# A change to a kernel

A Trainium2 kernel in raw Bass. Each change is traced through the code before it is run; then its result is given, and at the end why.

## The inputs

From the reference program:

~~~python
D_MODEL = 2048
BATCH = 1
SEQ = 256
DEPTH = 1
GRID_W = 64
CTX_LEN = 256
MIX_W = D_MODEL
GDN_W = MIX_W // 2
HYENA_W = MIX_W - GDN_W
GDN_HEADS = 8
GDN_HEAD_DIM = GDN_W // GDN_HEADS
GDN_CONV = 5
GDN_CHUNK = 64
HYENA_CONV = 3
HYENA_EMB = 33
HYENA_FILTER_W = 64
HYENA_DECAY_TARGET = 1e-2
HYENA_FAST_PCT = 0.3
HYENA_SLOW_PCT = 1.5
D_FF = ((8 * D_MODEL // 3 + 255) // 256) * 256
EPS = 1e-6
COL_K = 0
COL_V = COL_K + GDN_W
COL_Q = COL_V + GDN_W
COL_BETA = COL_Q + GDN_W
COL_Z = COL_BETA + 4 * GDN_HEADS
COL_HY = COL_Z + GDN_W
IN_COLS = COL_HY + 3 * HYENA_W
kernel_name = "hybrid_gdn_hyena_prefix_dit_block"
~~~

The reference program's inputs, by name, type and shape:

~~~text
x: float32 [1, 256, 2048]
c: float32 [1, 2048]
ctx: float32 [1, 256, 2048]
c_ctx: float32 [2048]
w_mod: float32 [1, 2048, 12288]
b_mod: float32 [1, 12288]
norm_pre_mix: float32 [1, 2048]
norm_post_mix: float32 [1, 2048]
norm_pre_ffn: float32 [1, 2048]
norm_post_ffn: float32 [1, 2048]
w_in: float32 [1, 2048, 7200]
conv_qkv: float32 [1, 5, 3072]
a_log: float32 [1, 2, 8]
dt_bias: float32 [1, 2, 8]
gdn_norm: float32 [1, 128]
conv_hy: float32 [1, 3, 3072]
conv_hy_b: float32 [1, 3072]
filt_w1: float32 [1, 33, 64]
filt_b1: float32 [1, 64]
filt_freq1: float32 [1, 64]
filt_w2: float32 [1, 64, 64]
filt_b2: float32 [1, 64]
filt_freq2: float32 [1, 64]
filt_w3: float32 [1, 64, 64]
filt_b3: float32 [1, 64]
filt_freq3: float32 [1, 64]
filt_w4: float32 [1, 64, 2048]
hyena_bias: float32 [1, 1024]
w_out: float32 [1, 2048, 2048]
w_gate: float32 [1, 2048, 5632]
w_up: float32 [1, 2048, 5632]
w_down: float32 [1, 5632, 2048]
~~~

## The kernel

This version passes the check below. Parts that the changes do not touch are left out, as marked.

~~~python
from contextlib import ExitStack
import numpy as np
import concourse.bass as bass
from concourse import mybir
F32 = mybir.dt.float32
F32R = mybir.dt.float32r
BF16 = mybir.dt.bfloat16
I32 = mybir.dt.int32
ALU = mybir.AluOpType
ACT = mybir.ActivationFunctionType
P = 128
D = 2048
KT_N = D // P
SEQ = 256
TOK = 512
# ... lines 16 to 29 left out
TILE = 2048
ORDER = ((2, 3, 0, 1), (3, 2, 1, 0))
# ... lines 32 to 34 left out
class Phase:
    def __init__(self, name, n, iters, raw=None, split=None, joined=False, loads=None):
        self.name, self.n, self.iters, self.joined = name, n, iters, joined
        self.loads = loads or [1] * n
        self.raw = raw or [j % RAW_SLOTS for j in range(n)]
        self.split = split or [j % SPLIT_SLOTS for j in range(n)]
class Stream:
    def __init__(self, phases):
        self.phases, base = {p.name: p for p in phases}, 0
        raw, split = [], []
# ... lines 45 to 51 left out
    def tile(self, p, i, j):
        return p.base + p.n * i + j
# ... lines 54 to 66 left out
    def at(self, t):
        p = next(p for p in reversed(list(self.phases.values())) if t >= p.base)
        return p, (t - p.base) // p.n, (t - p.base) % p.n
    def refill(self, p, i, j):
        if isinstance(i, int):
            t = self.tile(p, i, j)
            return [self.at(u) for u in range(t + 1, min(t + 4, self.total)) if self.release[u] == t]
        found = None
        for n in range(p.iters if p.joined else p.iters - 1):
            t = self.tile(p, n, j)
            ahead = [u - t for u in range(t + 1, min(t + 4, self.total)) if self.release[u] == t]
            if found is None:
                found = ahead
            if found != ahead:
                raise ValueError(f"{p.name}: tile {j} is followed by {found} and {ahead}")
        return [(p, i + (j + a) // p.n, (j + a) % p.n) for a in found]
    def landed(self, p, i, j):
        s = p.raw[j]
        before = sum(1 for t in range(p.base) if self.raw[t] == s)
        loads = [n if r == s else 0 for n, r in zip(p.loads, p.raw)]
        return 16 * (before + sum(loads) * i + sum(loads[:j + 1]))
def levels_mask():
    i, j = np.arange(CH)[:, None], np.arange(CH)[None, :]
    return np.stack([((i // (2 * s)) == (j // (2 * s))) & ((i // s) % 2 == 1) & ((j // s) % 2 == 0) for s in LEVELS])
def host_constants():
    f = np.float32
    i, j = np.arange(P)[:, None], np.arange(P)[None, :]
    c = {}
    m = levels_mask()
    pairs = m | m.transpose(0, 2, 1)
    blocks = np.stack([np.where((i // s) % 2 == 0, i >= j, i <= j) for s in LEVELS[1:]])
# ... lines 98 to 104 stand in the diff
    tile = lambda a: a.astype(f).reshape(2, P, SEQ).transpose(1, 0, 2)
    c["c_dft"] = np.stack([tile(C), tile(S), tile(C.T / SEQ), tile(-S.T / SEQ)], axis=1).copy()
    t32 = np.arange(SEQ, dtype=f)
    t01 = (t32 / f(SEQ - 1)).astype(f)
    bands = (EMB - 1) // 2
    freqs = np.linspace(1e-4, bands - 1, bands, dtype=f)
    ang = (f(2.0 * np.pi / SEQ) * t32[:, None] * freqs[None, :]).astype(f)
    z = np.concatenate([t01[:, None], np.cos(ang), -np.sin(ang)], axis=-1).astype(f)
# ... lines 113 to 119 stand in the diff
    ctx = ExitStack()
    with ctx:
        base0 = (nc.sbuf_base + 63) // 64 * 64
        KB = 1024
        def at(name, kb, shape, dt=F32):
            return nc.alloc_sbuf_tensor_at(name, shape, dt, offset=base0 + int(kb * KB))
        def sem(name):
            return ctx.enter_context(nc.semaphore(name))
        hh = at("h_hi", 0, [P, KT_N, TOK], F32R)
        hl = at("h_lo", 32, [P, KT_N, TOK], F32R)
# ... lines 130 to 139 stand in the diff
        modc = at("mod", 128, [P, 2, 96])
        bmod = at("bmod", 128.75, [P, 96])
        taps = at("taps", 129.125, [P, HEADS, 15])
# ... lines 143 to 146 left out
        hv = [at(f"head_vectors{u}", kb, [P, 7 * NCHUNK * 2]) for u, kb in enumerate((131, 205.0625))]
# ... lines 148 to 173 left out
        att, bS, vt = ([at(f"{n}{d}", G0_ + 34 + 2 * q + d, [P, 2, P]) for d in range(2)] for q, n in enumerate(("attn", "S", "v_new")))
# ... lines 175 to 177 left out
        trir = at("triangles", 205.75, [P, 2, P], F32R)
        bMr, bYr, bDTr, bDr = (at(n, G0_ + 1 + 2 * q, [P, NCHUNK, P], F32R)
                               for q, n in ((1, "g_f_hi"), (2, "g_b_lo"), (3, "g_f_lo"), (4, "g_b_hi")))
# ... lines 181 to 201 stand in the diff
        hb0 = at("hy_bias", 36, [1, HY_CH])
        fw = at("filter_w", 40, [P, 3 * FW + 2 * HY_CH])
        ab = at("taps_sum_diff", 48, [P, 2, 2, HY_CH])
# ... lines 205 to 211 stand in the diff
        pp = [[at(f"prod{part}{f}", kb, [P, HY_CH]) for f, kb in enumerate(kbs)]
              for part, kbs in enumerate(((162.0625, 166.0625), (170.0625, 179.0625)))]
        hyt = at("hy_products", 175.0625, [P, 2, 2, SEQ])
# ... lines 215 to 234 left out
        dss = at("down_sumsq", 21.0625, [P, 4, 2])
        rdiag = at("rms_diagonal", 20, [P, 2, P])
        res = at("result", 48, [P, KT_N, SEQ])
# ... lines 238 to 244 stand in the diff
        Fa0 = Phase("ffa0", 4, 1, [2, 0, 1, 2], [0, 2, 1, 0])
        Fa, Fb = Phase("ffa", 4, 5, RAW_OF_4, [1, 0] * 2), Phase("ffb", 4, 16, RAW_OF_4, [1, 0] * 2)
        DN_TILES = FF_T // 4
        DN = Phase("down", 44, 1, split=[1, 0] * 22, loads=[2 if q in (2, 5, 8) else 1 for q in range(DN_TILES)] * 4)
        st = Stream([GA, H0, Hf, H, HT, W0, W, Fa0, Fa, Fb, DN])
        st.plan()
        N_CONST, N_HEAD_CONST = 2, 6
        in_order = lambda a, p, first: (A[a], [first + j for j in range(p.n)], p.n)
# ... lines 253 to 259 left out
        DNK = 11
        kri_d = nc.dram_tensor("k_re_im_spilled", (P, KT_N, SEQ), F32, kind="Internal").ap()
        landed = [sem(f"raw_landed{s}") for s in range(RAW_SLOTS)]
        hi_ready, lo_ready, w_used = sem("w_hi_ready"), sem("w_lo_ready"), sem("w_tile_used")
        head_consts_in = sem("head_consts_in")
        c_in, consts_in, res_in, stored = sem("c_in"), sem("consts_in"), sem("res_in"), sem("stored")
        x_in = [sem(f"x_in{j}") for j in range(4)]
        cs_ready, cs_act, xsq_done, xsum_done, xn_done = sem("c_ready"), sem("c_act"), sem("x_squared"), sem("x_summed"), sem("x_normed")
        xsq_used, xsum_rows = sem("x_sq_used"), sem("x_sum_rows")
        mod_landed = [sem(f"mod_landed{s}") for s in range(len(mraw))]
        lev_in, rates_in, rates_pe, win_ready = sem("lev_in"), sem("window_rates_in"), sem("window_rates_spread"), sem("window_ready")
        mod_used, rows_out, rows_t, mod_cols = sem("mod_tile_used"), sem("mod_rows_out"), sem("mod_rows_t"), sem("mod_cols")
        mpiece_landed, mtile_landed, dpiece_landed = ([sem(f"mod_{n}_landed{s}") for s in range(c)]
                                                      for n, c in (("head", 3), ("out", 2), ("down", 4)))
        first_landed, first_used = [sem(f"mod_first_landed{j}") for j in range(4)], sem("mod_first_used")
        mtile_done, macc_used = sem("mod_late_piece_done"), sem("mod_sum_used")
        scal_ready, hx_ready, h_hi, h_lo = sem("scales_ready"), sem("h_ctx_scaled"), sem("h_hi_ready"), sem("h_lo_ready")
# ... lines 277 to 283 left out
        filt_in, filt_in2, fl_pe, fl_act, fl_dve = (sem("filter_mlp_in"), sem("filter_in"), sem("filter_pe"), sem("filter_act"),
                                                    sem("filter_dve"))
        filt_pad, filt_in_w = sem("filter_rows_padded"), sem("filter_inner_weights_in")
        kri_out, kri_in, dft_in = sem("k_re_im_stored"), sem("k_re_im_back"), sem("dft_back")
# ... lines 288 to 304 left out
        def wait_step(e, s, kind, h, name):
# ... lines 306 to 317 left out
        def w_sp(e, d, h, name):
            wait_step(e, scan_pe[d], "sp", h, name)
# ... lines 320 to 329 left out
        def tile_number(p, i, j):
            return st.tile(p, i, j) - 1
# ... lines 332 to 348 left out
        IDN, TRI, ONES = sq[:, 0], (sq[:, 1], sq[:, 2]), sq[:, 3]
        hvv = [t[:].rearrange("p (t c d) -> p t c d", t=7, c=NCHUNK) for t in hv]
        BETA, HALF_BETA, EG, NEG_BETA_EG, E_REM, E_LAST, BETA_GAP = range(7)
# ... lines 352 to 373 left out
        def split_hi(e, p, i, j):
            e.wait_ge(landed[p.raw[j]], st.landed(p, i, j))
            e.copy(whi[p.split[j]][:], raw[p.raw[j]][:]).then_inc(hi_ready, 1)
        def split_lo(e, p, i, j):
            e.wait_ge(hi_ready, st.tile(p, i, j) + 1)
            e.tensor_tensor(wlo[p.split[j]][:], raw[p.raw[j]][:], whi[p.split[j]][:].bitcast(F32),
                            ALU.subtract).then_inc(lo_ready, 1)
        def refill(e, split, p, i, j):
            e.wait_ge(w_used, st.tile(p, i, j) + 1)
            for u in st.refill(p, i, j):
                split(e, *u)
        def tile_done(e, p, i, j):
            e.wait_ge(w_used, st.tile(p, i, j) + 1)
        def tile_ready(e, p, i, j):
            e.wait_ge(hi_ready, st.tile(p, i, j) + 1)
            e.wait_ge(lo_ready, st.tile(p, i, j) + 1)
# ... lines 390 to 510 left out
        def uh_pe(pe, h, taps):
            pe.wait_ge(taps_done, taps)
            for t in range(2):
# ... lines 514 to 522 stand in the diff
            for k in range(k0, k1):
                last = mm3(pe, b[:, :n], p.split[j], k, hh[:, k, :n], hl[:, k, :n], k == 0, k == KT_N - 1)
            if k1 == KT_N:
                last.then_inc(w_used, 1)
        def filter_mlp_pe(pe, l):
            if l:
                pe.wait_ge(fl_act, l)
                pe.wait_ge(filt_in_w, 16 * 2)
            else:
                pe.wait_ge(filt_in, 16 * 3)
            w, x = (fw[0:FW, l * FW:(l + 1) * FW], fm[0:FW, 0]) if l else (fw[0:EMB, 0:FW], fm[0:EMB, 3])
            pe.matmul(G[3][0:FW, 0:SEQ], w, x, start=True, stop=True).then_inc(fl_pe, 1)
        def filter_taps_pe(pe, s):
            t, n = s // 4, s % 4
            if s == 0:
                pe.wait_ge(fl_act, 3)
# ... lines 539 to 544 left out
        def filter_dft_pe(pe, q, t):
            part, f, n = q // 4, (q // 2) % 2, q % 2
            if t == 0:
                if q == 0:
                    pe.wait_ge(fl_dve, 12)
                if q >= 3:
                    pe.wait_ge(fl_act, q + 1)
# ... lines 552 to 579 left out
        def first_out_piece(pe, j, q):
# ... lines 581 to 591 left out
            if q == 3:
                last.then_inc(w_used, 1)
        def gates_pe(pe, slot):
# ... lines 595 to 599 left out
            elif slot == 3:
# ... lines 601 to 603 left out
                pe.matmul(G[2][:, 0:64], ONES, gt[:, :, :], start=True, stop=True).then_inc(gates_t, 1)
# ... lines 605 to 658 left out
        def _(pe):
            def chunk(m, *between):
                for j in range(4):
                    t = 4 * m + j
                    s = MOD_SLOT[t]
# ... lines 664 to 674 stand in the diff
            def rows_to_columns(m):
                pe.wait_ge(rows_out, m + 1)
                if m:
                    pe.wait_ge(mod_cols, m)
                for b in range(4):
                    last = pe.matmul(G[1][:, b * 2:(b + 1) * 2], rows[:, b * P:(b + 1) * P], sel[:], start=True, stop=True)
                last.then_inc(rows_t, 1)
            def gates_part(k0, k1):
                if k0 == 0:
                    tile_ready(pe, GA, 0, 0)
                for k in range(k0, k1):
                    pe.wait_ge(h_lo, k + 1)
                    last = mm3(pe, G[2][:, :TOK], GA.split[0], k, hh[:, k, :], hl[:, k, :], k == 0, k == KT_N - 1)
                return last
# ... lines 689 to 695 stand in the diff
                pe.matmul(G[2][:, :], ONES, rr[:, 2], start=True, stop=True).then_inc(xsum_done, 1)
            def mlp(l):
                filter_mlp_pe(pe, l)
            def taps_(s0, s1):
                for s in range(s0, s1):
                    filter_taps_pe(pe, s)
            def spectrum(n):
                filter_dft_pe(pe, n // 2, n % 2)
            def first_chunk(j):
                pe.wait_ge(first_landed[j], 16)
                for kk in range(4):
# ... lines 707 to 746 stand in the diff
            last.then_inc(rows_t, 1)
            head_pe(pe, Hf, 0, 0, 0, 0)
            for i in range(H.iters):
# ... lines 750 to 752 left out
            def out_tile(j):
# ... lines 754 to 757 left out
                last.then_inc(w_used, 1)
                sum_squares(j + 1, (j + 1) % 2, False)
            def sum_squares(m, u, first, last=False):
                pe.wait_ge(wo_sq, m + 1)
                pe.matmul(G[0][:, :SEQ], ONES, osq[:, u], start=first, stop=last).then_inc(wo_sum, 1)
# ... lines 763 to 777 left out
            for k in range(KT_N):
                pe.wait_ge(s2_sq, k // 4 + 1 if k < 12 else k - 8)
                pe.matmul(G[3][:, :SEQ], ONES, xsq2[:, k % 8], start=(k == 0), stop=(k == KT_N - 1)).then_inc(s2_sum, 1)
# ... lines 781 to 785 left out
            def ff_tiles(p, i, m0, j0=0):
                for j in range(j0, 4):
# ... lines 788 to 792 left out
                    last.then_inc(w_used, 1)
            tile_ready(pe, Fa0, 0, 1)
            pe.wait_ge(ff_act, 1)
            for k in range(KT_N):
                pe.wait_ge(h2_lo, k + 1)
                for j in range(2):
                    last = mm_pair(pe, O[j], Fa0.split[j], k, h2[:, k], h2h[:, k], k == 0, k == KT_N - 1)
                    if k == KT_N - 1:
                        last.then_inc(w_used, 1)
# ... lines 802 to 806 left out
            for i in range(DN.iters):
                for j in range(DN.n):
# ... lines 809 to 823 left out
                    last.then_inc(w_used, 1)
# ... lines 825 to 885 left out
        def scan_act_(act, h, u, step):
# ... lines 887 to 893 left out
            for d in BOTH:
                w_sp(act, d, h, f"z{n}")
                if n < 3:
                    act.activation(vs[d][:], F[d][:, at_chunk(0)], ACT.Copy,
                                   scale=hvv[u][:, E_REM, ORDER[d][n], d:d + 1]).then_inc(scan_act[d], 1)
                if n >= 2:
                    act.copy(vt[d][:, 1], F[d][:, at_chunk(0)]).then_inc(scan_act[d], 1)
        def uh_act(act, h):
            act.wait_ge(uh_t, h + 1)
            act.copy(utok[:, :, bass.ds(h * P, P)], OO[:, 2 * P:4 * P].rearrange("p (t n) -> p t n", t=2)).then_inc(uh_out, 1)
        def filter_sin(act, l):
            act.wait_ge(fl_dve, l + 1)
            act.activation(fm[0:FW, 0], fm[0:FW, 1], ACT.Sin).then_inc(fl_act, 1)
        def filter_evac(act, q):
            part, f, n = q // 4, (q // 2) % 2, q % 2
            act.wait_ge(fl_pe, 12 + q)
            act.copy(kri_f[part][:, f, 2 * n:2 * n + 2], G[3 + q % 3][:, :].rearrange("p (c n) -> p c n", c=2)).then_inc(fl_act, 1)
        @block.scalar
        def _(act):
            act.dma_start(fw[0:EMB, 0:FW], A["filt_w1"]).then_inc(filt_in, 16)
# ... lines 914 to 931 stand in the diff
                if m:
                    act.wait_ge(rows_t, m)
                act.copy(rows[:], mod_bank(m)[:, :]).then_inc(rows_out, 1)
            def h_part(i):
                act.wait_ge(scal_ready, i + 1)
                for k in range(4 * i, 4 * i + 4):
                    act.activation(xc[:, k, 0:SEQ], xc[:, k, 0:SEQ], ACT.Identity, bias=modc[:, 0, k:k + 1],
                                   scale=scal[:, 0, 0, k:k + 1])
                act.drain()
                for k in range(4 * i, 4 * i + 4):
                    act.wait_ge(hx_ready, k + 1)
# ... lines 943 to 981 stand in the diff
            act.activation(gb[32:48, 0], G[2][32:48, :TOK], ACT.Identity, bias=small[32:48, 1:2])
            act.activation(small[32:48, 4:5], small[32:48, 0:1], ACT.Exp)
            act.drain()
            act.activation(gb[32:48, 1], gb[32:48, 0], ACT.Abs)
            act.drain()
            act.activation(gb[32:48, 1], gb[32:48, 1], ACT.Exp, scale=-1.0)
            act.drain()
            act.activation(gb[32:48, 1], gb[32:48, 1], ACT.Ln, bias=1.0).then_inc(gates_act, 1)
            def evac_qkv(p, i, j, h, t, middle):
                tile_done(act, p, i, j)
                if t:
                    act.wait_ge(taps_done, taps_count(h - 1, t - 1))
# ... lines 994 to 1000 stand in the diff
            def evac_z(p, i, j, h):
                tile_done(act, p, i, j)
                wait_count(act, zs_done, h)
                act.copy(zbuf[:], O[p.split[j]][:, :SEQ]).then_inc(evac, 1)
            def z_tanh_(p, i, j, h):
                act.wait_ge(evac, tile_number(p, i, j) + 1)
                w_ov(act, h - 1, "mix")
                act.activation(zs[:], zbuf[:], ACT.Tanh, scale=0.5).then_inc(z_tanh, 1)
            def evac_hy(p, i, j, taps_before, dst, middle, bias):
# ... lines 1010 to 1013 left out
                act.activation(dst, o, ACT.Identity, scale=middle, bias=bias).then_inc(evac, 1)
            def conv_tanh(h, t):
# ... lines 1016 to 1018 left out
                act.activation(th[:, 0:n], silu[t][:], ACT.Tanh, scale=0.5).then_inc(tanh_st, 1)
            def gates_act2():
                act.wait_ge(gates_dve, 4)
                act.activation(tabs[:, 4:6], tabs[:, 4:6], ACT.Exp)
# ... lines 1023 to 1038 stand in the diff
                def rp():
                    if not (isinstance(g, int) and g == 0):
                        act.wait_ge(w_used, st.tile(p, i, j0))
                        split_hi(act, p, i, j0 + 1)
                def mc():
                    act.drain()
                    act.copy(mct[:].unsqueeze(1), taps[:, bass.ds(g + 1, 1), 2:15:5])
                    act.copy(hmct[:, 0:3].unsqueeze(1), hytaps[:, bass.ds(g, 1), 1:9:3])
# ... lines 1047 to 1074 left out
            def tail_act():
# ... lines 1076 to 1103 left out
                def mh_(h0, h1):
                    w_ov(act, h1 - 1, "mix")
                    tile_done(act, HT, 0, HT.n - 1)
                    act.copy(mh[:, h0:h1], mixf[:, h0:h1]).then_inc(mix_hi, 1)
                def yh(c):
                    tile_done(act, HT, 0, HT.n - 1)
                    act.wait_ge(hy_y, c + 1)
                    act.copy(mh[:, 8 + 2 * c:10 + 2 * c], x0[:, 2 * c:2 * c + 2]).then_inc(y_hi, 1)
                act.wait_ge(w_used, st.tile(HT, 0, 0))
# ... lines 1113 to 1122 left out
            act.wait_ge(kri_out, 32)
# ... lines 1124 to 1128 left out
            def out_act(p, j, m):
# ... lines 1130 to 1133 left out
                act.activation(osq[:, j % 2], O[j % 2][:, :SEQ], ACT.Square).then_inc(wo_sq, 1)
                act.sem_inc(wo_free, 1)
            def root_guess(summed, sums):
                act.wait_ge(summed, KT_N)
                act.activation(r2[:, 0], sums[:, :SEQ], ACT.Ln, bias=small[:, 9:10], scale=1.0 / D).then_inc(r_ln, 1)
                act.drain()
                act.activation(r2[:, 0], r2[:, 0], ACT.Exp, scale=-0.5).then_inc(r_exp, 1)
            def out_last(j):
# ... lines 1142 to 1144 left out
                act.activation(osq[:, j], O[j][:, :SEQ], ACT.Square).then_inc(wo_sq, 1)
# ... lines 1146 to 1153 left out
            def res_squares(k0, k1):
                act.wait_ge(post1, k1)
                if k1 > 8:
                    act.wait_ge(s2_sum, k1 - 8)
                act.activation(xsq2[:, k0 % 8:(k1 - 1) % 8 + 1], xres[:, k0:k1], ACT.Square).then_inc(s2_sq, 1)
# ... lines 1159 to 1184 left out
            def ff_act_(p, i, m0):
                for u in range(2):
# ... lines 1187 to 1189 left out
                    act.copy(gs[:, u], gate[:, SEQ:]).then_inc(ff_half, 1)
# ... lines 1191 to 1194 left out
                    act.copy(uh[:, u], up[:, SEQ:]).then_inc(ff_half, 1)
                    refill(act, split_hi, p, i, 2 * u + 1)
                    act.wait_ge(ff_act, m + 3)
                    act.copy(fhi[:, bass.ds(m, 1), :], fa[:, u:u + 1]).then_inc(ff_hi, 1)
# ... lines 1199 to 1203 left out
            for i in range(DN.iters):
                for j in range(DN.n):
                    n, q = DN_GROUP(i, j)
                    refill(act, split_hi, DN, i, j)
                    if q == DN_TILES - 1:
                        for t in range(2):
# ... lines 1210 to 1212 left out
                            act.activation(dsq[:, t], b[:, :], ACT.Square, accum_out=dss[:, n, t:t + 1]).then_inc(dn_sq, 1)
# ... lines 1214 to 1217 left out
        mulv, addv, subv = ALU.mult, ALU.add, ALU.subtract
# ... lines 1219 to 1394 left out
        def _(v):
# ... lines 1396 to 1409 left out
            def mod_columns(m):
                c0 = 4 * (m // 2) + 16 * (m % 2)
                v.wait_ge(rows_t, m + 1)
                v.tensor_tensor(modc[:, :, c0:c0 + 4], G[1][:, 0:8].rearrange("p (b q) -> p q b", q=2),
                                bmod[:, c0:c0 + 4].unsqueeze(1).broadcast_to([P, 2, 4]), addv).then_inc(mod_cols, 1)
            def h_scales(i):
                v.drain()
                for s_ in range(2):
                    last = v.scalar_tensor_tensor(out=scal[:, s_, 0, 4 * i:4 * i + 4], in0=modc[:, s_, 16 + 4 * i:20 + 4 * i],
                                                  scalar=1.0, in1=vec[:, 0, 4 * i:4 * i + 4], op0=addv, op1=mulv)
                last.then_inc(scal_ready, 1)
                v.drain()
                for k in range(4 * i, 4 * i + 4):
                    v.tensor_scalar(xc[:, k, SEQ:TOK], xc[:, k, SEQ:TOK], scal[:, 1, 0, k:k + 1], modc[:, 1, k:k + 1],
                                    mulv, addv).then_inc(hx_ready, 1)
            def h_rest(i):
                for k in range(4 * i, 4 * i + 4):
                    v.wait_ge(h_hi, k + 1)
                    v.tensor_tensor(hl[:, k], xc[:, k], hh[:, k].bitcast(F32), subv).then_inc(h_lo, 1)
# ... lines 1429 to 1434 left out
            mod_columns(0)
            v.wait_ge(xsum_done, 1)
            v.tensor_scalar(rr[:, 1], G[2][:, :], 1.0 / D, EPS, mulv, addv)
# ... lines 1438 to 1464 stand in the diff
            v.tensor_scalar(gb[0:16, 0], gb[0:16, 0], 0.5, 0.5, mulv, addv)
            v.scalar_tensor_tensor(out=gb[32:48, 1], in0=gb[32:48, 0], scalar=0.0, in1=gb[32:48, 1], op0=ALU.max, op1=addv)
            v.drain()
            v.tensor_scalar(gb[32:48, 0], gb[32:48, 1], small[32:48, 4:5], -1.0, mulv, mulv).then_inc(gates_dve, 1)
# ... lines 1469 to 1471 left out
            def conv_qkv(p, i, j, t, taps_):
                v.wait_ge(evac, tile_number(p, i, j) + 1)
                n = silu[t].shape[1]
                conv(v, silu[t][:], pre[:, 0:n], lambda q: taps_[:, 5 * t + q:5 * t + q + 1], KW).then_inc(taps_done, 1)
# ... lines 1476 to 1490 left out
            def gates_dve2(slot):
# ... lines 1492 to 1507 left out
                elif slot == 5:
# ... lines 1509 to 1511 left out
                    v.tensor_scalar(tabs[:, HALF_BETA], tabs[:, BETA], 0.5, None, mulv)
                    v.tensor_tensor(tabs[:, BETA_GAP, :, 0:HEADS], tabs[:, BETA, :, 0:HEADS], tabs[:, BETA, :, HEADS:], subv)
                    v.memset(tabs[:, BETA_GAP, :, HEADS:], 0.0)
# ... lines 1515 to 1521 stand in the diff
                    conv_silu(0, t)
                    if t == 0:
                        gates_dve2(5)
                v.wait_ge(lev_in, 16)
                v.wait_ge(rows_t, 9)
                v.tensor_tensor(modc[:, 0, 48:52], G[4][:, 0:8:2], bmod[:, 48:52], addv)
            def head_dve(p, i, j0, g, u):
                def re(t):
                    refill(v, split_lo, p, i, j0 + t)
                def rp():
                    if not (isinstance(g, int) and g == 0):
                        v.wait_ge(w_used, st.tile(p, i, j0))
# ... lines 1534 to 1569 left out
            def tail_dve():
# ... lines 1571 to 1613 left out
                v.wait_ge(w_used, st.tile(HT, 0, 0))
# ... lines 1615 to 1628 left out
            v.wait_ge(kri_out, 32)
# ... lines 1630 to 1638 left out
            def split_half(s):
                p, i, j = third_ff
                v.wait_ge(hi_ready, st.tile(p, i, j) + 1)
# ... lines 1642 to 1670 left out
            def h2_rms(k0, k1):
                v.wait_ge(h2_s, k0 // 4 + 1)
                v.tensor_tensor(h2f[:, k0:k1], h2f[:, k0:k1], mid(r2[:, 0], k1 - k0), mulv).then_inc(h2_f, k1 - k0)
# ... lines 1674 to 1686 left out
            split_half(1).then_inc(lo_ready, 1)
# ... lines 1688 to 1743 left out
        def _(g):
# ... lines 1745 to 1753 left out
            g.dma_start(fw[0:FW, FW:2 * FW], A["filt_w2"]).then_inc(filt_in_w, 16)
            g.dma_start(fw[0:FW, 2 * FW:3 * FW], A["filt_w3"]).then_inc(filt_in_w, 16)
            g.dma_start(vec[:], A["norms_t"]).then_inc(consts_in, 16)
            g.dma_start(bmod[:], A["b_mod_t"]).then_inc(consts_in, 16)
            g.wait_ge(lo_ready, 1)
            g.wait_ge(mod_used, 32)
            g.dma_start(small[32:48, 0:1], A["a_log_t"]).then_inc(head_consts_in, 16)
            g.dma_start(small[32:48, 1:2], A["dt_bias_t"]).then_inc(head_consts_in, 16)
            g.dma_start(taps[:], A["conv_qkv_t"]).then_inc(head_consts_in, 16)
            g.dma_start(hytaps[:], A["conv_hy_t"]).then_inc(head_consts_in, 16)
# ... lines 1764 to 1774 stand in the diff
                head_load(2 * i + 2, 0)
            w_ov(g, HEADS - 1, "mix")
            by_pairs = A["w_mod_t"].rearrange("(c g) p (h f) -> g h p c f", g=4, h=2)
# ... lines 1778 to 1789 left out
        def _(sp):
            def load(p, i, j):
                n = st.free(st.raw, p, i, j)
                if n is not None:
                    sp.wait_ge(lo_ready, n)
                if p is DN:
                    n, q = DN_GROUP(i, j)
                    rows_ = A["w_down_t"].rearrange("(g n b) p f -> g p n b f", n=4, b=4)[n]
                    to = raw[p.raw[j]][:].rearrange("p (n k f) -> p n k f", n=4, k=4)
                    k0 = 4 * q
                    while k0 < 4 * q + 4:
                        k1 = min(4 * q + 4, k0 // DNK * DNK + DNK)
                        sp.dma_start(to[:, :, k0 - 4 * q:k1 - 4 * q],
                                     rows_[:, :, k0 // DNK, k0 % DNK * P:(k0 % DNK + k1 - k0) * P].rearrange("p n (k f) -> p n k f", f=P))\
                            .then_inc(landed[p.raw[j]], 16)
                        k0 = k1
                    return
                    return
                a, first, step = src[p.name]
                sp.dma_start(raw[p.raw[j]][:], a[step * i + first[j]]).then_inc(landed[p.raw[j]], 16)
            def stream(p):
                if p.iters <= 2:
                    for i in range(p.iters):
                        for j in range(p.n):
                            if p is HT and j == 4:
                                sp.wait_ge(macc_used, HEADS - 1)
                                sp.dma_start(dft[:], A["c_dft"]).then_inc(dft_in, 16)
                                tile_done(sp, H, 2, 7)
                                sp.wait_ge(kri_out, 32)
                                sp.dma_start(kri, kri_d).then_inc(kri_in, 16)
                            if p is W and j == 2:
                                sp.wait_ge(hy_b, 4)
                            if p is Fa0 and j == 2:
                                tile_done(sp, HT, 0, HT.n - 1)
                                sp.wait_ge(hy_p, 8)
                                sp.dma_start(xres[:], A["xres_t"]).then_inc(res_in, 16)
                            load(p, i, j)
                else:
                    with sp.Fori(0, p.iters) as i:
                        for j in range(p.n):
                            load(p, i, j)
            def mod_load(t):
                s = MOD_SLOT[t]
# ... lines 1833 to 1855 stand in the diff
                sp.dma_start(kri_d[:, 8 * part:8 * part + 8], kri_f[part][:].rearrange("p f c n -> p (f c) n")).then_inc(kri_out, 16)
            for p in (Hf, H, HT, W0):
                stream(p)
            stream(W)
            j = W.n - 1
            sp.wait_ge(landed[W.raw[j]], st.landed(W, 0, j))
            for p in (Fa0, Fa, Fb, DN):
                stream(p)
            for m in range(KT_N):
                sp.wait_ge(fin, m + 1)
                sp.dma_start(out[m], res[:, m]).then_inc(stored, 16)
            sp.wait_ge(stored, 16 * KT_N)
# ... lines 1868 to 1927 left out
~~~

## The check

Each version is built for the chip and then run in the instruction-level simulator with its race detector on. The run must end, and the outputs must be finite and agree with the reference within bounds. A version can fail by a data race, a semaphore race, a deadlock, NaN or inf, wrong values, a read of memory that it has not written, or a refusal by the build. The simulator fills memory that was never written with NaN and refuses most reads of bytes that still belong to an earlier tile.

## Change 1, to the kernel above

~~~diff
--- before.py
+++ after.py
@@ -98,7 +98,7 @@
     masks = np.concatenate([pairs, blocks]).transpose(1, 0, 2).astype(f)
     halves = (masks.view(np.uint32) >> 16).astype(np.uint16)
     c["c_lev"] = np.ascontiguousarray(halves).view(np.float32)
-    c["c_sq"] = np.stack([i == j, i <= j, i >= j, np.ones((P, P), bool)]).transpose(1, 0, 2).astype(f).copy()
+    squares = np.stack([i == j, i <= j, i >= j, np.ones((P, P), bool)]).transpose(1, 0, 2).astype(f).reshape(P, 4 * P)
     t = np.arange(SEQ, dtype=np.float64)[:, None]
     w = 2 * np.pi * (np.arange(SEQ, dtype=np.float64)[None, :] + 0.5) / (2 * SEQ)
     C, S = np.cos(t * w), np.sin(t * w)
@@ -113,7 +113,7 @@
     c["c_pos"] = z.T.copy()
     hi, lo = np.log(1e-2) / 0.3, np.log(1e-2) / 1.5
     deltas = np.abs(np.linspace(lo, hi, HY_CH, dtype=f))
-    c["c_times"] = (-t01).reshape(2, P).T.copy()
+    c["c_sq"] = np.concatenate([squares, (-t01).reshape(2, P).T], axis=1).astype(f).copy()
     c["c_rates"] = deltas.reshape(1, HY_CH).copy()
     return c
 def build(nc, A, out):
@@ -130,10 +130,11 @@
         raw = [at(f"w_raw{s}", 64 + 8 * s, [P, TILE]) for s in range(RAW_SLOTS)]
         whi = [at(f"w_hi{s}", 88 + 8 * s, [P, TILE], F32R) for s in range(SPLIT_SLOTS)]
         wlo = [at(f"w_lo{s}", 104 + 8 * s, [P, TILE], F32R) for s in range(SPLIT_SLOTS)]
-        whi.append(at("w_hi_extra", 156, [P, TILE], F32R))
-        wlo.append(at("w_lo_extra", 132, [P, TILE], F32R))
+        whi += [at("w_hi_extra", 156, [P, TILE], F32R), at("w_hi_front", 188, [P, TILE], F32R)]
+        wlo += [at("w_lo_extra", 132, [P, TILE], F32R), at("w_lo_front", 80, [P, TILE], F32R)]
         lev = at("lev", 120, [P, 13, P], BF16)
-        sq = at("squares", 124, [P, 4, P])
+        sqt = at("squares", 124, [P, 4 * P + 2])
+        sq = sqt[:, 0:4 * P].rearrange("p (s n) -> p s n", s=4)
         tabs = at("tabs", 126, [P, 7, NCHUNK, 2 * HEADS])
         gt = at("g_tok", 123.25, [P, NCHUNK, 2 * HEADS])
         vec = at("vectors", 127.75, [P, 4, KT_N])
@@ -181,21 +182,21 @@
         rqe = at("q_scales", 205.3125, [P, 4])
         ssb = at("sumsq_o", 205.375, [P, 4, 2])
         xc = at("xc", 156, [P, KT_N, TOK])
-        xsq = at("x_sq", 188, [P, 4, TOK])
+        xsq = [at(f"x_sq{u}", kb, [P, 4, TOK]) for u, kb in enumerate((188, 148))]
         rr = at("rms", 192, [P, 3, TOK])
         rows = at("mod_rows", 198, [P, TOK])
         cpad = at("c_padded", 201.0625, [P, KT_N, 32])
         sel = at("row_select", 203.0625, [P, 2])
-        mraw = [at(f"w_mod_raw{s}", kb, [P, TILE]) for s, kb in enumerate((88, 104, 96, 112, 64, 72, 140, 188, 24))]
-        mraw_h = [at(f"w_mod_raw_h{j}", kb, [P, TILE]) for j, kb in enumerate((80, 164, 172, 180))]
-        MOD_SLOT = [0, 1, 2, 3, 4, 5, 0, 1, 2, 3] + [4, 5, 6, 0, 1] * 3 + [7, 5, 6, 8, 7, 5, 6]
+        mraw = [at(f"w_mod_raw{s}", kb, [P, TILE]) for s, kb in enumerate((88, 104, 96, 112, 64, 72, 140, 188, 24, 148))]
+        mraw_h = [at(f"w_mod_raw_h{j}", kb, [P, TILE]) for j, kb in enumerate((164, 172, 180, 148))]
+        MOD_SLOT = [0, 1, 2, 3, 4, 5, 6, 0, 1, 2, 3, 4, 5, 9, 6, 0, 4, 5, 6, 4, 5, 7, 8, 6, 4, 8, 6, 4, 8, 5, 4, 6]
         macc_h = at("w_mod_sum_h", 80, [P, 512])
         mpiece_h = [at(f"w_mod_piece_h{s}", 82 + 2 * s, [P, 512]) for s in range(3)]
         macc_o = at("w_mod_sum_o", 148, [P, 4, 512])
         mtile_o = [at(f"w_mod_tile_o{s}", 188 + 8 * s, [P, TILE]) for s in range(2)]
         macc_d = at("w_mod_sum_d", 22, [P, 512])
         mpiece_d = [at(f"w_mod_piece_d{s}", 24 + 2 * s, [P, 512]) for s in range(4)]
-        gb = at("gate_rows", 188, [P, 3, TOK])
+        gb = at("gate_rows", 158.0625, [P, 2, TOK])
         filt = at("filt", 8, [P, 2, 2 * HY_CH])
         dft_f = at("dft_front", 24, [P, 2, 2, SEQ])
         fm = at("filter_mlp", 28, [P, 4, SEQ])
@@ -205,7 +206,6 @@
         kri_f = [at(f"k_re_im_front{part}", kb, [P, 2, 4, SEQ]) for part, kb in enumerate((132, 148))]
         win = at("window", 80, [P, 2, HY_CH])
         wrates = at("window_rates", 32, [1, HY_CH])
-        wtimes = at("window_times", 0, [P, 2])
         fv = at("filter_v", 207.0625, [FW, 8])
         kri = at("k_re_im", 32, [P, KT_N, TOK])[:, :, SEQ:]
         dft = at("dft", 80, [P, 4, 2, SEQ])
@@ -238,7 +238,7 @@
         G = [ctx.enter_context(nc.psum_tensor(f"g{i}", [P, 512], F32)) for i in range(6)]
         O = [ctx.enter_context(nc.psum_tensor(f"o{i}", [P, 512], F32)) for i in range(2)]
         GA = Phase("gates", 1, 1, [2], [1])
-        H0, Hf = Phase("head0", 3, 1, [0, 1, 0]), Phase("heads_first", 6, 1, [1, 0] * 3, [1, 0] * 3)
+        H0, Hf = Phase("head0", 3, 1, [2, 1, 0], [0, 3, 0]), Phase("heads_first", 6, 1, [1, 0] * 3, [1, 0] * 3)
         H = Phase("heads", 12, 3, [1, 0] * 6, [1, 0] * 6, joined=True)
         HT = Phase("heads_tail", 11, 1, [1, 0] * 5 + [1], [1, 0] * 5 + [1])
         W0, W = Phase("out0", 2, 1), Phase("out", 14, 1)
@@ -514,9 +514,9 @@
                 last = pe.transpose(OO[:, at_chunk(2 + t)], cx1[:, at_chunk(t)], IDN)
             last.then_inc(uh_t, 1)
         def mod_bank(m):
-            return O[1] if m % 2 else O[0] if m < 4 else G[0]
+            return G[3] if m == 7 else O[1] if m % 2 else O[0] if m < 4 else G[0]
         def head_piece(pe, p, i, j, kind, k0, k1):
-            n, b = TOK if kind in "kv" else SEQ, O[p.split[j]]
+            n, b = TOK if kind in "kv" else SEQ, O[p.split[j] % 2]
             if k0 == 0:
                 tile_ready(pe, p, i, j)
                 wait_count(pe, evac, tile_number(p, i, j) - 1)
@@ -664,11 +664,13 @@
                     pe.wait_ge(mod_landed[s], 16 * MOD_SLOT[:t + 1].count(s))
                     if j == 0 and m >= 2:
                         pe.wait_ge(rows_out, m - 1)
+                    if t == 28:
+                        pe.wait_ge(fl_act, 11)
                     for kk in range(4):
                         last = pe.matmul(mod_bank(m)[32 * kk:32 * kk + 32, :], cpad[:, 4 * j + kk],
                                          mraw[s][:, kk * 512:(kk + 1) * 512], start=(j == 0), stop=(j == 3))
                     last.then_inc(mod_used, 1)
-                    if j == 1 and m:
+                    if j == 0 and m:
                         rows_to_columns(m - 1)
                     if j < len(between):
                         between[j]()
@@ -689,7 +691,7 @@
             def squares(j):
                 pe.wait_ge(xsq_done, j + 1)
                 for kk in range(4):
-                    last = pe.matmul(G[0][32 * kk:32 * kk + 32, :], ONES[:, 0:32], xsq[:, kk], start=(j == 0), stop=(j == 3))
+                    last = pe.matmul(G[0][32 * kk:32 * kk + 32, :], ONES[:, 0:32], xsq[j % 2][:, kk], start=(j == 0), stop=(j == 3))
                 last.then_inc(xsq_used, 1)
             def squares_sum():
                 pe.wait_ge(xsum_rows, 1)
@@ -707,40 +709,52 @@
                     last = pe.matmul(G[5][32 * kk:32 * kk + 32, :], cpad[:, 4 * j + kk], mraw_h[j][:, kk * 512:(kk + 1) * 512],
                                      start=(j == 0), stop=(j == 3))
                 last.then_inc(first_used, 1)
-            pe.wait_ge(c_in, 32)
-            pe.wait_ge(rates_in, 32)
-            for n in range(2):
-                last = pe.matmul(G[1 + n][:, :], ONES[0:1, :], wrates[:, n * 512:(n + 1) * 512], start=True, stop=True)
-            last.then_inc(rates_pe, 1)
             def spin(n):
                 for _ in range(n):
-                    pe.matmul(G[5][:, :], ONES, sq[:].rearrange("p s n -> p (s n)"), start=True, stop=True)
+                    pe.matmul(G[5][:, :], ONES, sqt[:, 0:4 * P], start=True, stop=True)
+            def rates():
+                pe.wait_ge(rates_in, 16)
+                for n in range(2):
+                    last = pe.matmul(G[1 + n][:, :], ONES[0:1, :], wrates[:, n * 512:(n + 1) * 512], start=True, stop=True)
+                last.then_inc(rates_pe, 1)
+            def spectra(n0, n1):
+                for n in range(n0, n1):
+                    spectrum(n)
+            def k_part(k0, k1):
+                head_piece(pe, H0, 0, 0, "k", k0, k1)
+            def v_part(k0, k1):
+                head_piece(pe, H0, 0, 1, "v", k0, k1)
+            def q_part(k0, k1):
+                head_piece(pe, H0, 0, 2, "q", k0, k1)
             pe.wait_ge(c_in, 32)
-            spin(8)
+            spin(4)
             mlp(0)
-            spin(6)
-            mlp(1)
+            rates()
             pe.wait_ge(cs_ready, 1)
-            chunk(0, lambda: (spin(4), mlp(2)), lambda: (spin(4), taps_(0, 3)), lambda: taps_(3, 8), lambda: squares(0))
-            chunk(1, lambda: squares(1), lambda: squares(2), lambda: squares(3), squares_sum)
-            for m in range(2, 6):
-                chunk(m, *(lambda n=n: spectrum(n) for n in range(4 * m - 8, 4 * m - 4)))
-            chunk(6, *(lambda k=k: gates_part(k, k + 2) for k in range(0, 8, 2)))
-            chunk(7, lambda: None, lambda: None, lambda: gates_part(8, 10), lambda: gates_part(10, 12))
+            chunk(0, lambda: (spin(2), mlp(1)), lambda: (spin(2), mlp(2)), lambda: (squares(0), taps_(0, 3)),
+                  lambda: (squares(1), taps_(3, 8)))
+            chunk(1, lambda: squares(2), lambda: (squares(3), squares_sum()))
+            chunk(2, lambda: spectra(0, 2), lambda: spectra(2, 3), lambda: spectra(3, 5), lambda: spectra(5, 6))
+            chunk(3, lambda: spectra(6, 8), lambda: spectra(8, 9), lambda: spectra(9, 11), lambda: spectra(11, 12))
+            chunk(4, lambda: spectra(12, 14), lambda: spectra(14, 16), lambda: gates_part(0, 2), lambda: gates_part(2, 4))
+            chunk(5, lambda: k_part(0, 2), lambda: k_part(2, 4), lambda: gates_part(4, 6), lambda: gates_part(6, 8))
+            chunk(6, lambda: k_part(4, 6), lambda: k_part(6, 8), lambda: gates_part(8, 10), lambda: gates_part(10, 12))
+            chunk(7, lambda: k_part(8, 10), lambda: k_part(10, 12), lambda: v_part(0, 2))
             rows_to_columns(7)
-            head_piece(pe, H0, 0, 0, "k", 0, 12)
+            v_part(2, 8)
             gates_part(12, KT_N).then_inc(w_used, 1)
-            head_piece(pe, H0, 0, 0, "k", 12, KT_N)
-            head_piece(pe, H0, 0, 1, "v", 0, 8)
+            k_part(12, KT_N)
+            v_part(8, KT_N)
+            first_chunk(0)
             gates_pe(pe, 1)
-            first_chunk(0)
-            head_piece(pe, H0, 0, 1, "v", 8, 12)
+            q_part(0, 4)
+            first_chunk(1)
             gates_pe(pe, 3)
-            first_chunk(1)
-            head_piece(pe, H0, 0, 1, "v", 12, KT_N)
+            q_part(4, 8)
             first_chunk(2)
+            q_part(8, 12)
             first_chunk(3)
-            head_piece(pe, H0, 0, 2, "q", 0, KT_N)
+            q_part(12, KT_N)
             pe.wait_ge(rows_out, 9)
             for b in range(4):
                 last = pe.matmul(G[4][:, b * 2:(b + 1) * 2], rows[:, b * P:(b + 1) * P], sel[:], start=True, stop=True)
@@ -914,18 +928,17 @@
             act.dma_start(fm[0:EMB, 3], A["c_pos"]).then_inc(filt_in, 16)
             act.dma_start(fv[:], A["filt_v"]).then_inc(filt_in, 16)
             act.dma_start(wrates[:], A["c_rates"]).then_inc(rates_in, 16)
-            act.dma_start(wtimes[:], A["c_times"]).then_inc(rates_in, 16)
             act.dma_start(fw[0:FW, 3 * FW:3 * FW + 2 * HY_CH], A["filt_w4"]).then_inc(filt_in2, 16)
+            for k in range(0, KT_N, 4):
+                act.dma_start(xc[:, k:k + 4], A["xc_t"][:, k:k + 4]).then_inc(x_in[k // 4], 16)
             act.dma_start(hb0[:], A["hyena_bias"]).then_inc(filt_in2, 16)
             act.dma_start(dft_f[:], A["c_dft"][:, 0:2]).then_inc(filt_in2, 16)
             act.wait_ge(c_in, 32)
             act.activation(cvec[:, 1], cvec[:, 0], ACT.Tanh, scale=0.5).then_inc(cs_act, 1)
-            for k in range(0, KT_N, 4):
-                act.dma_start(xc[:, k:k + 4], A["xc_t"][:, k:k + 4]).then_inc(x_in[k // 4], 16)
             act.wait_ge(rates_pe, 1)
             for t in range(2):
                 for n in range(2):
-                    last = act.activation(win[:, t, n * 512:(n + 1) * 512], G[1 + n][:, :], ACT.Exp, scale=wtimes[:, t:t + 1])
+                    last = act.activation(win[:, t, n * 512:(n + 1) * 512], G[1 + n][:, :], ACT.Exp, scale=sqt[:, 4 * P + t:4 * P + t + 1])
             last.then_inc(win_ready, 1)
             def rows_evac(m):
                 act.wait_ge(mod_used, 4 * m + 4)
@@ -943,39 +956,42 @@
                     act.copy(hh[:, k], xc[:, k]).then_inc(h_hi, 1)
             def squares(j):
                 act.wait_ge(x_in[j], 16)
-                if j:
-                    act.wait_ge(xsq_used, j)
-                act.activation(xsq[:], xc[:, 4 * j:4 * j + 4], ACT.Square).then_inc(xsq_done, 1)
+                if j >= 2:
+                    act.wait_ge(xsq_used, j - 1)
+                act.activation(xsq[j % 2][:], xc[:, 4 * j:4 * j + 4], ACT.Square).then_inc(xsq_done, 1)
             for l in range(3):
                 filter_sin(act, l)
             squares(0)
+            squares(1)
             rows_evac(0)
-            for j in range(1, 4):
-                squares(j)
+            squares(2)
+            squares(3)
             act.wait_ge(xsq_used, 4)
             act.activation(rr[:, 2], G[0][:, :], ACT.Copy, scale=1.0 / 32).then_inc(xsum_rows, 1)
             rows_evac(1)
             filter_evac(act, 0)
             filter_evac(act, 1)
             rows_evac(2)
+            split_hi(act, GA, 0, 0)
             filter_evac(act, 2)
+            h_part(0)
             filter_evac(act, 3)
+            filter_evac(act, 4)
             rows_evac(3)
-            h_part(0)
-            filter_evac(act, 4)
             filter_evac(act, 5)
-            rows_evac(4)
-            split_hi(act, GA, 0, 0)
-            h_part(1)
+            act.wait_ge(mod_used, 16)
+            split_hi(act, H0, 0, 0)
             filter_evac(act, 6)
             filter_evac(act, 7)
+            h_part(1)
+            rows_evac(4)
             rows_evac(5)
+            act.wait_ge(mod_used, 22)
+            split_hi(act, H0, 0, 1)
             h_part(2)
             rows_evac(6)
-            split_hi(act, H0, 0, 0)
             rows_evac(7)
             h_part(3)
-            refill(act, split_hi, GA, 0, 0)
             act.wait_ge(gates_dve, 1)
             act.wait_ge(head_consts_in, 16 * N_HEAD_CONST)
             act.activation(gb[0:16, 0], G[2][0:16, :TOK], ACT.Tanh, scale=0.5)
@@ -994,7 +1010,7 @@
                 else:
                     wait_count(act, taps_done, taps_count(h - 2, 5))
                 w_ip(act, h - 1, "tok")
-                o, s = O[p.split[j]], 1 if t == 2 else 2
+                o, s = O[p.split[j] % 2], 1 if t == 2 else 2
                 view = o[:, :s * SEQ].rearrange("p (s n) -> p s n", s=s)
                 act.copy(pre[:, 0:s, 2:2 + SEQ], view)
                 act.activation(silu[t][:], view, ACT.Copy, scale=middle).then_inc(evac, 1)
@@ -1023,16 +1039,20 @@
                 act.activation(tabs[:, 3], tabs[:, 2], ACT.Exp)
                 act.activation(tabs[:, 2], tabs[:, 2], ACT.Exp).then_inc(gates_act, 1)
             def first_act():
+                act.wait_ge(w_used, st.tile(H0, 0, 0) + 1)
+                split_hi(act, H0, 0, 2)
                 for t in range(3):
-                    refill(act, split_hi, H0, 0, t)
+                    if t == 1:
+                        split_hi(act, Hf, 0, 0)
+                    elif t == 2:
+                        act.wait_ge(rows_t, 8)
+                        act.wait_ge(first_used, 4)
+                        act.copy(rows[:], G[5][:, :]).then_inc(rows_out, 1)
+                        refill(act, split_hi, H0, 0, t)
                     evac_qkv(H0, 0, t, 0, t, taps[:, 0, 5 * t + 2:5 * t + 3])
                     conv_tanh(0, t)
                     if t == 0:
                         gates_act2()
-                    if t == 1:
-                        act.wait_ge(rows_t, 8)
-                        act.wait_ge(first_used, 4)
-                        act.copy(rows[:], G[5][:, :]).then_inc(rows_out, 1)
             def head_act(p, i, j0, g, u):
                 def re(t):
                     refill(act, split_hi, p, i, j0 + t)
@@ -1438,27 +1458,32 @@
             v.drain()
             newton(v, rr[:, 0], rr[:, 1], rr[:, 2])
             mod_columns(1)
-            for k in range(KT_N):
-                v.tensor_tensor(xc[:, k], xc[:, k], rr[:, 0], mulv)
+            def x_normed(k0, k1):
+                for k in range(k0, k1):
+                    last = v.tensor_tensor(xc[:, k], xc[:, k], rr[:, 0], mulv)
+                return last
+            x_normed(0, 4)
+            h_scales(0)
+            x_normed(4, 8)
+            split_lo(v, GA, 0, 0)
             mod_columns(2)
-            h_scales(0)
             h_rest(0)
+            x_normed(8, KT_N).then_inc(xn_done, 1)
             mod_columns(3)
             h_scales(1)
+            split_lo(v, H0, 0, 0)
+            h_rest(1)
             mod_columns(4)
-            split_lo(v, GA, 0, 0)
-            h_rest(1)
             mod_columns(5)
             h_scales(2)
+            split_lo(v, H0, 0, 1)
             h_rest(2)
             mod_columns(6)
-            split_lo(v, H0, 0, 0)
             mod_columns(7)
             h_scales(3)
             h_rest(3)
             v.drain()
             v.memset(gb[0:48], 0.0).then_inc(gates_dve, 1)
-            refill(v, split_lo, GA, 0, 0)
             v.wait_ge(head_consts_in, 16 * N_HEAD_CONST)
             v.tensor_scalar(small[:, 3:4], small[:, 2:3], 0.5, None, mulv)
             v.wait_ge(gates_act, 1)
@@ -1515,7 +1540,10 @@
             def first_dve():
                 gates_dve2(1)
                 for t in range(3):
-                    refill(v, split_lo, H0, 0, t)
+                    if t < 2:
+                        split_lo(v, *((H0, 0, 2), (Hf, 0, 0))[t])
+                    else:
+                        refill(v, split_lo, H0, 0, t)
                     conv_qkv(H0, 0, t, t, taps[:, 0])
                     if t == 0:
                         gates_dve2(3)
@@ -1764,11 +1792,14 @@
             g.dma_start(hybias[:], A["conv_hy_b_t"]).then_inc(head_consts_in, 16)
             g.dma_start(small[:, 2:3], A["gdn_norm_t"]).then_inc(head_consts_in, 16)
             for j in range(4):
-                if j == 1:
-                    g.wait_ge(h_lo, KT_N)
+                if j < 2:
+                    g.wait_ge(h_lo, (8, KT_N)[j])
+                elif j == 3:
+                    g.wait_ge(kri_out, 32)
                 g.dma_start(mraw_h[j][:], A["w_mod_t"][48 + j]).then_inc(first_landed[j], 16)
             g.dma_start(lev[:].bitcast(F32), A["c_lev"]).then_inc(lev_in, 16)
             g.wait_ge(first_used, 4)
+            g.wait_ge(w_used, st.tile(H0, 0, 1) + 1)
             head_load(0, 0)
             with g.Fori(0, H.iters) as i:
                 head_load(2 * i + 1, 1)
@@ -1833,23 +1864,30 @@
                 before = [u for u in range(t) if MOD_SLOT[u] == s]
                 if before:
                     sp.wait_ge(mod_used, before[-1] + 1)
-                if t == 25:
-                    sp.wait_ge(scal_ready, 1)
-                elif t == 28:
+                if t == 13:
+                    sp.wait_ge(xsq_used, 4)
+                elif t == 21:
+                    sp.wait_ge(xn_done, 1)
+                elif t == 22:
                     sp.wait_ge(fl_act, 11)
+                elif t == 29:
+                    sp.wait_ge(lo_ready, 3)
                 sp.dma_start(mraw[s][:], A["w_mod_t"][4 * (t // 8) + 16 * (t // 4 % 2) + t % 4]).then_inc(mod_landed[s], 16)
             sp.dma_start(cvec[:, 0], A["c_t"]).then_inc(c_in, 16)
-            sp.dma_start(sq[:], A["c_sq"]).then_inc(c_in, 16)
+            sp.dma_start(sqt[:], A["c_sq"]).then_inc(c_in, 16)
+            sp.wait_ge(c_in, 32)
+            sp.wait_ge(filt_in, 16 * 3)
             for t in range(32):
                 mod_load(t)
-                if t == 15:
+                if t == 10:
                     sp.wait_ge(fl_dve, 11)
                     load(GA, 0, 0)
-                elif t == 25:
+                elif t == 17:
+                    load(H0, 0, 0)
+                elif t == 23:
                     sp.wait_ge(mod_used, 21)
-                    load(H0, 0, 0)
+                    load(H0, 0, 1)
             sp.wait_ge(mod_used, 31)
-            load(H0, 0, 1)
             load(H0, 0, 2)
             sp.wait_ge(fl_act, 11)
             for part in range(2):
~~~

### Trace

1. Hunks in order.
- Host: `c_sq` becomes [128, 514], with the two time columns appended; `c_times` goes.
- Buffers: `w_hi_front` at 188 and `w_lo_front` at 80 become split slot 3. `sqt` is at 124, `x_sq` becomes two buffers (188, 148), the `mraw` list gains slot 9 at 148, `mraw_h` is at 164/172/180/148, `gb` is at 158.0625 with 2 rows, and `wtimes` goes.
- `H0` takes raw [2,1,0] and split [0,3,0]; chunk 7 accumulates in G[3]; `O[p.split[j] % 2]`.
- PE: new interleaving of rates, spectra, gates, k, v and q; `rows_to_columns` at j == 0.
- ACT and DVE: new order of splits, evacuations and `h_part`; `xn_done`.
- Pool and SP: new waits before `mraw_h`, `head_load` and the mod loads.

2. `sqt` is 514*4 = 2056 bytes from 124 KiB, so 8 bytes fall on `tabs` at 126. Is anything lost? The tail columns are read only by the window Exp on ACT, after `act.wait_ge(c_in, 32)`. `tabs` is written in the gates work, far behind `win_ready`. PE reads columns 0:512 only. A [P,1] fp32 scale operand is legal on ACT, and by the reads and writes above the overlap is harmless.

3. Start-up. `rates()` waits for `rates_in` 16, which now has one DMA. ACT blocks on `rates_pe` before the sines, and PE reaches `rates()` after mlp(0) without needing ACT. mlp(1) waits `fl_act` 1, given after the window. G[1] and G[2] are rewritten only behind `rows_out` 1 and `xsum_rows`, both later on ACT.

4. Squares. ACT fills buffers 0 and 1, then `rows_evac(0)` needs `mod_used` 4. PE runs t=0..3 with squares(0) and squares(1), needing `xsq_done` 1 and 2, both already issued. squares(2) waits `xsq_used` 1. No cycle. G[0] holds an open group while taps run between squares; the taps' banks are left out. The groups taps_(0,3), then the rest, and `filter_evac` reading `G[3 + q % 3]` suggest G[3..5], but the printed lines do not settle it.

5. MOD_SLOT has 32 entries. Slot 9 (148) is only t=13, behind `xsq_used` 4, so `x_sq1` is free. `kri_f[1]`, also at 148, is first written by `filter_evac(4)`, which waits `fl_pe` 16; spectrum 9 is issued after the t=13 matmul. The Trainium skill's TensorE page says matmuls complete in program order, so that read is finished. `mraw_h[3]` at 148 waits `kri_out` 32, both stores.

6. Slot 7 (188) is t=21, behind `xn_done`, so `rr[:, 0]` at 192 is no longer read. Slot 8 (24..32) is t=22, 25, 28; the first waits `fl_act` 11, clearing `dft_f` and `fm`. It also lies on `hh` k=12..15, written by h_part(3) after `rows_evac(7)`, hence `mod_used` 32.

7. Splits against mod slots. GA uses whi 96 (slot 2: t=2, 9) and wlo 112 (slot 3: t=3, 10); `rows_evac(2)` has waited 12. H0 tile 0 uses 88 (t=0, 7, 15) and 104 (t=1, 8), behind `mod_used` 16. H0 tile 1 uses 188 (t=21), behind 22. `w_lo_front` at 80 covers raw 2: DVE writes it after its own split_lo of H0 tile 0, which waited for ACT's hi split.

8. Raw slots. H0 tile 1 goes to 72 behind `mod_used` 21 (slot 5, t=20). t=29 reuses slot 5 and waits `lo_ready` 3 (GA, tile 0, tile 1). H0 tile 2 goes to 64 behind 31, covering t=30. Hf tile 0 follows the same wait, past t=29.

9. Does a head piece read `hl` too early? `head_piece` has no `h_lo` wait. k_part(0,4) comes in chunk 5, after gates_part(0,4) in chunk 4; k_part(4,8) in chunk 6 after gates_part(4,8); k_part(8,12) after gates_part(8,12); k_part(12) after gates_part(12). The v pieces keep the same order. Each is behind an `h_lo` wait on PE.

10. `hh` k=0..3 (0..8) are written while spectra still run; `filt` starts at 8. `hl` k=0..3 (32..40) cover `wrates` and `hb0`; the reader of `hb0` is left out. `hh` k=4..7 falls on `filt`, and h_part(1) follows filter_evac(7).

11. Banks. Chunk 5 is in O[1], with k in O[0], whose m=2 rows were read before `rows_out` 3, awaited in chunk 4. v enters O[1] in chunk 7, after `rows_out` 6. G[3] at t=28 waits `fl_act` 11, all evacuations. q enters O[0] after `evac` 1.

12. Deadlock walk. Chunk 4 needs `rows_out` 4: ACT's rows_evac(3) follows evac(4), which needs spectrum 9 in chunk 3. q=5 waits `fl_act` 6 (evac 2), before h_part(0) on ACT. Chunk 5's rows_to_columns(4) needs rows_evac(4), behind h_part(1); DVE's h_scales(1) needs `rows_t` 4, given at chunk 4's start. h_part(2) needs `rows_t` 6, from chunk 6 j=0, needing rows_evac(5) already past. SP at t=29 needs DVE's third lo split, behind h_scales(2). All advance.

13. DVE order: h_scales(i) needs columns 2i and 2i+1; they precede it for i=0..3. x_normed(4,8) and (8,16) precede h_scales(1), which drains first.

14. `first_act`: `w_used` 2 means GA and k are used, so split 0 is free for H0 tile 2. Hf tile 0 takes split 1, GA's. Hi order is 4, 5, and DVE's `split_lo` tuple follows the same order. The later refill of tile 3 yields tile 5 if `plan` records split 0. Tile 4's distance of four from GA lies outside `t + 4`; the explicit split supplies it, though any check in `plan` is unseen.

15. `gb` (158.0625..162.0625) lies on `xc` k=1..3. The memset follows h_rest(3) and a drain, and `h_hi` 16 shows ACT has finished. mraw_h[0] at 164 is `xc` k=4..7, behind `h_lo` 8. Where `pre`, `silu` and `th` lie is left out, so overlap with `gb` or `w_hi_front` (188..196, live until v ends) cannot be tested. The printed uses of `gb` are rows 0 and 1.

16. `head_load(0,0)` writes around 80..88, under `w_lo_front`. The added `w_used` wait of tile 2 + 1 = 3 needs GA, k and v done, so it is safe.

17. No fault appears in the printed lines. The riskiest new access is `w_lo_front` at 80, over raw 2 and the piece buffers; `g.wait_ge(w_used, st.tile(H0, 0, 1) + 1)` closes its end and the drain in DVE's `h_scales(2)` its start. The remaining risk is unseen scratch under 188..196 or 158..162, which would show as a race. The forecast is a pass.

Verdict before the run: it passes the check (chance of passing: 73 in 100).

### Result

The version failed with a data race.

~~~text
PsumBankConflict: PSUM bank conflict (core 0): Activation READ(g2) and the earlier PE WRITE(g2) both use PSUM bank 2, partitions 0-31, and nothing orders them: the earlier instruction is PE instruction #322 and engine Activation is only synchronized with PE instructions through #292.
Prior Instruction I-633 :  PE Matmult out=[dt.float32@g2_set:[[512, 128], [1, 512]]] in=[dt.float32r@h_hi_49_set+7680:[[8192, 128], [1, 512]], dt.float32r@w_lo1_57_set+1920:[[2048, 128], [1, 128]]] start_tensor_calc=False stop_tensor_calc=True tile_size=(128, 128) tile_position=(0, 0)  update:S[w_tile_used]++1
Current Instruction I-7997 : ACT Activation wait:S[head_consts_in]>=96 out=[dt.float32@gate_rows_164_set:[[1024, 16], [1, 512]]] in=[dt.float32@g2_set:[[512, 16], [1, 512]], 0, 0.5, 0] func=ActivationFunctionType.Tanh 
~~~

## Trying a fix

The message pairs the Tanh over `G[2][0:16, :TOK]` with PE #322, the matmul that closes the gates group and raises `w_used`; ACT is ordered only through #292. The code gives the same gap. `h_part(3)` waits for `scal_ready` 4, which rests on `rows_to_columns(7)`. After that PE runs `v_part(2, 8)`, 6*3 = 18 matmuls, and `gates_part(12, KT_N)`, 4*3 = 12: 292 + 30 = 322. The Tanh's own waits are `gates_dve` 1 and `head_consts_in`, and neither comes from PE. The deleted `refill(act, split_hi, GA, 0, 0)` held the only `w_used` 1 wait. A repair can restore that wait without the split. It belongs before ACT's first read of the gates sum in G[2]; DVE's deleted refill needs none, since DVE waits for `gates_act` there and its later splits follow `hi_ready`.

~~~diff
--- before.py
+++ after.py
@@ -993,4 +993,5 @@
             rows_evac(7)
             h_part(3)
+            tile_done(act, GA, 0, 0)
             act.wait_ge(gates_dve, 1)
             act.wait_ge(head_consts_in, 16 * N_HEAD_CONST)
~~~

`tile_done` waits for `w_used` 1, raised by the last gates matmul, so every ACT read of G[2] follows it. No new cycle appears: by then ACT has issued both `H0` splits, `rows_evac(7)` and all `h_hi` increments that PE needs to reach that matmul, and DVE's part does not wait for the gates. The remaining risk is a second race in left-out scratch or in the reordered head work, which the first failure may have hidden. Chance of passing: 73 in 100.

The patched version passed the check.

The pass confirms that `tile_done(act, GA, 0, 0)` closes the conflict and that no further fault stops the check; the patched version was not run on a chip. It cures the fault, keeps all of the change and gives up only an overlap that was never allowed. Just before the Tanh would serve too. "held the only `w_used` 1 wait" is true of ACT alone: the deleted `refill(v, split_lo, GA, 0, 0)` held one. "every ACT read of G[2]" is false: the window Exp reads `G[1 + n][:, :]` earlier. Three matmuls per `mm3` is a left-out line's count.

## Why change 1 failed

The deciding rule is on the Trainium skill's PSUM page: two engines must not touch one bank and quadrant unordered. Before the change, the wait at the head of `refill` kept it here. `gates_dve` 1 shows only that PE's operands are ready. By that page, an overlap on a chip raises `PSUM_COLLISION` and the read mostly gets wrong data; without one, the Tanh could still read an unfinished sum.

The trace in hindsight. Step 1 reduced the ACT and DVE hunks to "new order of splits, evacuations and `h_part`". It listed neither deleted `GA` refill, nor the wait that the printed body of `refill` puts first.

Step 11 then covered only O[0], O[1] and G[3], and never followed G[2] from the last gates matmul to its reader. Step 15 checked the destination `gb` of that same activation but not its source. Asking which wait on ACT covers `gates_part(12, KT_N)` would have found none.

Step 17's "No fault appears in the printed lines" is therefore false. The slot and load counts in steps 5 to 8 hold on recount, and the patched version leaves them as they are.

To carry over. When a prefetch helper such as `refill` is replaced by a direct split, list the waits inside the helper and find every later read or write on that engine, PSUM evacuations included, that relied on them. Readiness of a matmul's operands does not show its completion.
